# A change to a kernel

A Trainium2 kernel in Tile for eight cores. Each change is traced through the code before it is run; then its result is given, and at the end why.

## The inputs

From the reference program:

~~~python
D_MODEL = 2048
BATCH = 1
SEQ = 256
DEPTH = 1
DIFF_WIDTH = D_MODEL // 2
SB_WIDTH = D_MODEL - DIFF_WIDTH
DIFF_QK_DIM = 64
DIFF_V_DIM = 2 * DIFF_QK_DIM
DIFF_HEADS = DIFF_WIDTH // DIFF_V_DIM
SB_HEAD_DIM = 128
SB_HEADS = SB_WIDTH // SB_HEAD_DIM
D_FF = 4 * D_MODEL
ROPE_THETA = 500000.0
ROPE_FRACTION_DEN = 4
BLOCK_Q = 128
NORM_EPS = 1e-6
NEG_INF = -1e30
PROJ_SPLITS = (
    2 * DIFF_HEADS * DIFF_QK_DIM,
    2 * DIFF_HEADS * DIFF_QK_DIM,
    DIFF_HEADS * DIFF_V_DIM,
    SB_HEADS * SB_HEAD_DIM,
    SB_HEADS * SB_HEAD_DIM,
    SB_HEADS * SB_HEAD_DIM,
)
PROJ_WIDTH = sum(PROJ_SPLITS)
kernel_name = "hymba_diff_stickbreaking_hybrid"
_first_inputs = setup_float32
_narrow_inputs = setup_float32
~~~

The reference program's inputs, by name, type and shape, before any split over the cores:

~~~text
x: bfloat16 [1, 256, 2048]
ln1: bfloat16 [1, 2048]
w_in: bfloat16 [1, 2048, 6144]
lambda_q1: bfloat16 [1, 64]
lambda_k1: bfloat16 [1, 64]
lambda_q2: bfloat16 [1, 64]
lambda_k2: bfloat16 [1, 64]
diff_head_norm: bfloat16 [1, 128]
sb_head_norm: bfloat16 [1, 128]
w_out: bfloat16 [1, 2048, 2048]
ln2: bfloat16 [1, 2048]
w_mlp_in: bfloat16 [1, 2048, 8192]
w_mlp_out: bfloat16 [1, 8192, 2048]
ln_f: bfloat16 [2048]
~~~

## The kernel

This version passes the check below. Lines that stand in the diff are not repeated here, as marked.

~~~python
import math
import numpy as np
import ml_dtypes
import concourse.bass as bass
from concourse import mybir
BF = mybir.dt.bfloat16
F32 = mybir.dt.float32
ACT = mybir.ActivationFunctionType
ALU = mybir.AluOpType
AX = mybir.AxisListType
NEG = -1e30
THETA = 500000.0
def input_shard_spec():
    every = ("core_a", "core_b", "hbm")
    return {
        "x": (None, None, every),
        "ln1": (None, every),
        "ln2": (None, every),
        "w_in": (None, None, every),
        "w_out": (None, None, every),
        "w_mlp_in": (None, None, every),
        "w_mlp_out": (None, every, None),
    }
def _tables():
    i = np.arange(128)
    cols = {}
    parts = []
    def put(name, a):
        start = sum(p.shape[1] for p in parts)
        parts.append(np.asarray(a, np.float32).reshape(128, -1))
        cols[name] = (start, start + parts[-1].shape[1])
    put("ident", np.eye(128))
    perm = np.zeros((128, 128))
    for u in (0, 64):
        for a in range(8):
            perm[u + a + 8, u + a] = 1
            perm[u + a, u + a + 8] = 1
    put("perm", perm)
    put("mdiff", np.where(i[None, :] <= i[:, None], 0.0, NEG))
    put("msb", np.where(i[:, None] < i[None, :], 0.0, NEG))
    put("later", (i[:, None] > i[None, :]) * 1.0)
    inv = THETA ** (-np.arange(0, 16, 2, dtype=np.float64) / 16)
    for t in range(2):
        pos = np.arange(128) + 128 * t
        ang = pos[None, :] * inv[:, None]
        c = np.ones((128, 128))
        s = np.zeros((128, 128))
        for u in (0, 64):
            c[u : u + 8] = np.cos(ang)
            c[u + 8 : u + 16] = np.cos(ang)
            s[u : u + 8] = -np.sin(ang)
            s[u + 8 : u + 16] = np.sin(ang)
        put(f"cos{t}", c)
        put(f"sin{t}", s)
    wide = np.zeros((128, 136))
    wide[i, (i % 16) * 8 + 7] = 1
# ... lines 57 to 62 stand in the diff
    x, w_in, w_out = ins["x"][0], ins["w_in"][0], ins["w_out"][0]
    w1, w2 = ins["w_mlp_in"][0], ins["w_mlp_out"][0]
# ... lines 65 to 70 stand in the diff
        tc.sbuf_pool(name="sb", bufs=1) as sb,
        tc.psum_pool(name="ps", bufs=4) as ps,
        tc.manual_schedule(),
    ):
        def T(name, shape, dt=BF):
            return sb.tile(shape, dt, name=name)
        def acc(name):
            return ps.tile([128, 512], F32, name=name, tag="acc")
        def att(name, dt=F32):
            return ps.tile([128, 512 if dt == F32 else 1024], dt, name=name, tag="att")
        const = T("const", [128, ncol])
        def C(name):
            a, b = cols[name]
            return const[:, a:b]
        ident = C("ident")
        xs = T("xs", [128, 2, 256])
        win = T("win", [128, 16, 768])
        wo = T("wo", [128, 16, 256])
        wm1 = T("wm1", [128, 16, 1024])
        wm2 = T("wm2", [128, 8, 2048])
        vecA = T("vecA", [2, 128])
        vecB = T("vecB", [8, 128])
        lnf = T("lnf", [128, 256])
        paced = []
        def load(dst, src, window=5):
            d = nc.sync.dma_start(out=dst, in_=src)
            if len(paced) >= window:
                tc.add_manual_dep(
                    d.ins,
                    paced[-window].ins.name,
                    mybir.DependencyInfo(mybir.DependencyClass.Sync, mybir.DependencyReason.DATA),
                    reason="bounded queue of weight loads",
# ... lines 103 to 130 stand in the diff
        eps, one = kc[:, 0:1], kc[:, 1:2]
        ones32 = T("ones32", [128, 128], F32)
        nc.vector.memset(ones32[:], 1.0)
        ones16 = T("ones16", [128, 128])
        nc.vector.memset(ones16[:], 1.0)
        ident32 = T("ident32", [128, 128], F32)
        comb32 = T("comb32", [128, 128], F32)
        xsend = [T(f"xsend{t}", [128, 256 + 2 * t]) for t in range(2)]
        xr = [T(f"xr{t}", [128, 8, 256 + 2 * t]) for t in range(2)]
        ssq = T("ssq", [128, 2], F32)
        ssr = T("ssr", [128, 8, 2], F32)
        send = [T(f"send{t}", [128, 8, 128]) for t in range(2)]
        recv = [T(f"recv{t}", [128, 8, 128]) for t in range(2)]
        mixs = [[T(f"mixs{t}{h}", [128, 128]) for h in range(2)] for t in range(2)]
        mixr = [[T(f"mixr{t}{h}", [128, 8, 128]) for h in range(2)] for t in range(2)]
        xgs = [[T(f"xgs{t}{m}", [128, 128]) for m in range(2)] for t in range(2)]
        xgr = [[T(f"xgr{t}{m}", [128, 8, 128]) for m in range(2)] for t in range(2)]
        ress = [T(f"ress{t}", [128, 8, 2, 16]) for t in range(2)]
        resr = [T(f"resr{t}", [128, 8, 2, 16]) for t in range(2)]
        rss = [[T(f"rss{t}{q}", [128, 512]) for q in range(4)] for t in range(2)]
        rsr = [[T(f"rsr{t}{q}", [128, 512]) for q in range(4)] for t in range(2)]
        ys = [T(f"ys{t}", [128, 256]) for t in range(2)]
        yr = [T(f"yr{t}", [128, 8, 256]) for t in range(2)]
        qz = [T(f"qz{t}", [128, 2, 128]) for t in range(2)]
        shared = [*xr, ssr, *recv, *mixr[0], *mixr[1], *xgr[0], *xgr[1], *resr, *rsr[0], *rsr[1], *yr]
        with tc.collective(
            replica_groups=[list(range(8))], shared_outs=[s[:] for s in shared], sems=len(shared)
        ) as cc:
            sem_of = {id(s): cc.sems[n] for n, s in enumerate(shared)}
            def exchange(dst, src, **pattern):
                inc = cc.remote_dma_broadcast_einops(dst[:], src[:], remote_sem=sem_of[id(dst)], **pattern)
                cc.wait_inc(sem_of[id(dst)], inc, acquire=[dst[:]])
            def rsqrt(dst, src, scale, bias):
                nc.scalar.activation(dst, src, ACT.Ln, bias=bias, scale=scale)
                nc.scalar.activation(dst, dst, ACT.Exp, scale=-0.5)
            g1 = T("g1", [128, 2], F32)
            junk = T("junk", [128, 256])
            sc = 128.0**-0.5
            r1c = [T(f"r1c{t}", [128, 2], F32) for t in range(2)]
            r1b = [T(f"r1b{t}", [128, 128], F32) for t in range(2)]
# ... lines 171 to 183 stand in the diff
                        exchange(xr[0], xsend[0], repeat="R p f -> S p R f")
                    nc.scalar.activation(junk[:], xs[:, t], ACT.Square, accum_out=ssq[:, t : t + 1])
                exchange(ssr, ssq, repeat="R p t -> S p R t")
                nc.vector.tensor_copy(ident32[:], ident)
            def stage_x1():
                nc.gpsimd.tensor_copy(xsend[1][:, 256:258], win[:, 12, 0:2])
                exchange_x1()
            def exchange_x1():
                inc = cc.remote_dma_broadcast_einops(
                    xr[1][:, :, 0:256], xsend[1][:, 0:256], remote_sem=sem_of[id(xr[1])], repeat="R p f -> S p R f"
                )
                cc.wait_inc(sem_of[id(xr[1])], inc, acquire=[xr[1][:]])
            def stage_r():
                ss = T("ss", [128, 2], F32)
                nc.vector.tensor_reduce(ss[:], ssr[:].rearrange("p r t -> p t r"), AX.X, ALU.add)
                rsqrt(ss[:], ss[:], 1.0 / 2048, eps)
                p = att("pr1")
                for t in range(2):
                    nc.vector.tensor_copy(r1c[t][:, 0:1], ss[:, t : t + 1])
                    nc.vector.tensor_scalar(r1c[t][:, 1:2], ss[:, t : t + 1], sc, None, ALU.mult)
                    dg = T(f"dg{t}", [128, 128], F32)
                    nc.vector.tensor_scalar(dg[:], ident32[:], ss[:, t : t + 1], None, ALU.mult)
                    yield
                    nc.tensor.matmul(
                        p[:, t * 128 : t * 128 + 128],
                        lhsT=ones32[:],
                        rhs=dg[:],
                        start=(t == 0),
                        stop=True,
                        skip_group_check=True,
                    )
                for t in range(2):
                    nc.scalar.activation(r1b[t][:], p[:, t * 128 : t * 128 + 128], ACT.Copy)
            def stage_fold(t):
                eng = (nc.vector, nc.gpsimd)[t]
                for dst, tab in ((fc[t], f"cos{t}"), (fs_[t], f"sin{t}")):
                    eng.tensor_tensor(dst[:, 128:256], C(tab), r1b[t][:], ALU.mult)
                    eng.tensor_scalar(dst[:, 0:128], dst[:, 128:256], 0.125, None, ALU.mult)
            def proj(t):
                pa, pb = acc(f"ppa{t}"), acc(f"ppb{t}")
                def mm(k, j):
                    dst = (pa if j < 3 else pb)[:, (j % 3) * 128 : (j % 3) * 128 + 128]
                    nc.tensor.matmul(
                        dst,
                        lhsT=win[:, k, j * 128 : j * 128 + 128],
                        rhs=xr[t][:, k // 2, (k % 2) * 128 : (k % 2) * 128 + 128],
                        start=(k == 0 and j in (0, 3)),
                        stop=(k == 15),
                        skip_group_check=True,
                    )
                last = 15 if t == 0 else 12
                for k in range(last):
                    for j in range(6):
                        mm(k, j)
                    yield
                for js in ((0, 1, 2), (3, 4, 5)):
                    for k in range(last, 16):
                        for j in js:
# ... lines 242 to 277 stand in the diff
            lm = T("lm", [128, 8], F32)
            cf = T("cf", [128, 4], F32)
            eps_d = cf[:, 3:4]
            def load_vectors():
                nc.gpsimd.dma_start(out=vecB[0:2, :], in_=ins["ln2"][0].rearrange("(c p) -> c p", p=128))
                nc.gpsimd.dma_start(out=vecB[2:3, :], in_=ins["diff_head_norm"][:, :])
                nc.gpsimd.dma_start(out=vecB[3:4, :], in_=ins["sb_head_norm"][:, :])
                for n, nm in enumerate(("lambda_q1", "lambda_k1", "lambda_q2", "lambda_k2")):
                    nc.gpsimd.dma_start(out=vecB[4 + n : 5 + n, 0:64], in_=ins[nm][:, :])
                for t in range(2):
                    nc.gpsimd.memset(qz[t][:], 0.0)
                    nc.gpsimd.memset(send[t][:], 0.0)
            def stage_gains():
                p = att("pgB")
                nc.tensor.matmul(p[:, 0:8], lhsT=vecB[:], rhs=const[0:8, 0:8], start=True, stop=True)
                nc.vector.tensor_copy(gB[:], p[:, 0:8])
                nc.vector.tensor_scalar(gB[:, 2:3], gB[:, 2:3], 0.8, None, ALU.mult)
                nc.vector.tensor_tensor(lm[:, 0:1], gB[:, 4:5], gB[:, 5:6], ALU.mult)
                nc.vector.tensor_tensor(lm[:, 1:2], gB[:, 6:7], gB[:, 7:8], ALU.mult)
                yield
                p = att("plm")
                nc.tensor.matmul(p[:, 0:2], lhsT=ones32[:], rhs=lm[:, 0:2], start=True, stop=True)
                nc.scalar.activation(lm[:, 2:4], p[:, 0:2], ACT.Exp)
                nc.vector.scalar_tensor_tensor(lm[:, 4:5], lm[:, 3:4], -0.2, lm[:, 2:3], ALU.add, ALU.subtract)
                nc.vector.tensor_scalar(lm[:, 6:7], lm[:, 4:5], -1.0, 1.0, ALU.mult, ALU.max)
                nc.vector.tensor_tensor(lm[:, 6:7], lm[:, 6:7], lm[:, 4:5], ALU.max)
                nc.vector.reciprocal(cf[:, 0:1], lm[:, 6:7])
                nc.vector.tensor_tensor(cf[:, 1:2], lm[:, 4:5], cf[:, 0:1], ALU.mult)
                nc.vector.tensor_tensor(cf[:, 2:3], lm[:, 6:7], lm[:, 6:7], ALU.mult)
                nc.vector.tensor_scalar(cf[:, 3:4], cf[:, 0:1], cf[:, 0:1], 1e-6, ALU.mult, ALU.mult)
# ... lines 308 to 350 stand in the diff
                for u in range(2):
# ... lines 352 to 358 stand in the diff
                        nc.tensor.matmul(
                            dst, lhsT=ident, rhs=C("msb"), start=(kt == 0), stop=False, skip_group_check=True
                        )
                    nc.tensor.matmul(
                        dst, lhsT=got(kt, 4), rhs=qs[:], start=(kt == 0 and t == 1), stop=True, skip_group_check=True
                    )
# ... lines 365 to 380 stand in the diff
                    for kt in range(nk):
                        dst = pd[:, u * n128 + kt * 128 : u * n128 + kt * 128 + 128]
                        if kt == t:
                            nc.tensor.matmul(
                                dst,
                                lhsT=ident,
                                rhs=C("mdiff"),
                                start=(u == 0 and kt == 0),
                                stop=False,
                                skip_group_check=True,
                            )
                        nc.tensor.matmul(
                            dst,
                            lhsT=qz[t][:, u, :],
                            rhs=kr[kt][:],
                            start=(u == 0 and kt == 0 and t == 1),
                            stop=True,
                            skip_group_check=True,
                        )
# ... lines 400 to 409 stand in the diff
                    pd[:, 0 : 2 * n128].rearrange("p (u k) -> p u k", u=2),
                    AX.X,
# ... lines 412 to 421 stand in the diff
                        pd[:, u * n128 : u * n128 + n128],
                        ACT.Exp,
                        bias=sm[:, u : u + 1],
                        accum_out=sm[:, 2 + u : 3 + u],
                    )
                yield
                pss = att(f"pss{t}")
                nc.tensor.matmul(
                    pss[:, 0:n128], lhsT=C("later"), rhs=sp[:], start=True, stop=(t == 0), skip_group_check=True
                )
                if t == 1:
# ... lines 433 to 480 stand in the diff
                def head(h, m):
                    for r in range(8):
                        nc.tensor.matmul(
                            px[m][:, 0:128],
                            lhsT=wo[:, h * 8 + r, m * 128 : m * 128 + 128],
                            rhs=mixr[t][h][:, r, :],
                            start=False,
                            stop=(h == 0 and r == 7),
                        )
                for m in range(2):
                    nc.tensor.matmul(
                        px[m][:, 0:128], lhsT=xs[:, t, m * 128 : m * 128 + 128], rhs=ident, start=True, stop=False
                    )
                    head(1, m)
                yield
# ... lines 496 to 501 stand in the diff
                    exchange(xgr[t][m], xgs[t][m], repeat="R p f -> S p R f")
                    yield
                for m in range(2):
                    nc.vector.tensor_copy(ress[t][:, :, m, :], px[m][:, 0:128].rearrange("p (s t) -> p s t", s=8))
                exchange(resr[t], ress[t], rearrange="R p S m t -> S p R m t")
            uT = [T(f"uT{t}", [128, 8, 128]) for t in range(2)]
            def m1(t):
                for f4 in range(2):
                    p = acc(f"pm1{t}{f4}")
                    for m in range(2):
                        for f in range(4):
                            ff = f4 * 4 + f
                            for r in range(8):
                                nc.tensor.matmul(
                                    p[:, f * 128 : f * 128 + 128],
                                    lhsT=wm1[:, 2 * r + m, ff * 128 : ff * 128 + 128],
                                    rhs=xgr[t][m][:, r, :],
                                    start=(m == 0 and f == 0 and r == 0),
                                    stop=(m == 1 and r == 7),
                                    skip_group_check=True,
                                )
                            if f % 2 == 1:
                                if m == 1 and f == 3:
                                    ru = sb.tile([128, 4, 128], F32, name=f"ru{t}{f4}", tag="ru")
                                    nc.scalar.activation(ru[:].rearrange("p a b -> p (a b)"), p[:], ACT.Relu)
                                    nc.vector.tensor_tensor(uT[t][:, f4 * 4 : f4 * 4 + 4, :], ru[:], ru[:], ALU.mult)
                                yield
            def m2(t):
                for q in range(4):
                    p = acc(f"pm2{t}{q}")
                    for ff in range(8):
                        nc.tensor.matmul(
                            p[:],
                            lhsT=uT[t][:, ff, :],
                            rhs=wm2[:, ff, q * 512 : q * 512 + 512],
                            start=(ff == 0),
                            stop=(ff == 7),
                        )
                        if ff in (1, 3, 5):
                            yield
                    nc.scalar.activation(rss[t][q][:, 0:256], p[:, 0:256], ACT.Copy)
                    nc.vector.tensor_copy(rss[t][q][:, 256:512], p[:, 256:512])
                    exchange(rsr[t][q], rss[t][q], rearrange="R (S t) f -> S (R t) f")
                    yield
            x1f = [T(f"x1f{t}", [128, 256], F32) for t in range(2)]
            fst = T("fst", [128, 16], F32)
            def stage_res(t):
                xc = sb.tile([128, 2, 16, 8], BF, name=f"xc{t}", tag="xc")
                for m in range(2):
                    nc.gpsimd.tensor_copy(xc[:, m], resr[t][:, :, m, :].rearrange("p b t -> p t b"))
                yield
                p = att(f"px1{t}")
                for m in range(2):
                    nc.tensor.matmul(
                        p[:, m * 128 : m * 128 + 128],
                        lhsT=xc[:, m].rearrange("p t b -> p (t b)"),
                        rhs=ident,
                        start=(m == 0),
                        stop=True,
                        skip_group_check=True,
                    )
                nc.vector.tensor_copy(x1f[t][:], p[:, 0:256])
                s = fst[:, 8 * t : 8 * t + 1]
                nc.scalar.activation(junk[:, 0:256], x1f[t][:], ACT.Square, accum_out=s)
                yield
                p = att(f"pv1{t}")
                nc.tensor.matmul(p[:, 0:1], lhsT=comb32[:], rhs=s, start=True, stop=True)
                v = fst[:, 8 * t + 1 : 8 * t + 2]
                nc.vector.tensor_scalar(v, p[:, 0:1], 1.0 / 2048, 1e-6, ALU.mult, ALU.add)
                nc.vector.reciprocal(v, v)
            out_v = out.rearrange("(h r t) (b f) -> h (t b) r f", h=2, r=8, b=8)
            def stage_f(t):
                p = att(f"pf{t}")
                a = cols["wide"][0]
                for b in range(8):
                    nc.tensor.matmul(
                        p[:, 0:256],
                        lhsT=const[:, a + 7 - b : a + 135 - b],
                        rhs=rsr[t][b // 2][:, (b % 2) * 256 : (b % 2) * 256 + 256],
                        start=(b == 0),
                        stop=(b == 7),
                    )
                xf = sb.tile([128, 256], F32, name=f"xf{t}", tag="xf")
                nc.vector.scalar_tensor_tensor(
                    xf[:], p[:, 0:256], fst[:, 8 * t + 1 : 8 * t + 2], x1f[t][:], ALU.mult, ALU.add
                )
                s = fst[:, 8 * t + 2 : 8 * t + 3]
                nc.scalar.activation(junk[:, 0:256], xf[:], ACT.Square, accum_out=s)
                yl = sb.tile([128, 256], F32, name=f"yl{t}", tag="yl")
                nc.vector.tensor_tensor(yl[:], xf[:], lnf[:], ALU.mult)
                yield
                p2 = att(f"pf2{t}")
                nc.tensor.matmul(p2[:, 0:1], lhsT=comb32[:], rhs=s, start=True, stop=True)
                rf = fst[:, 8 * t + 3 : 8 * t + 4]
                rsqrt(rf, p2[:, 0:1], 1.0 / 2048, eps)
                nc.vector.tensor_scalar(ys[t][:], yl[:], rf, None, ALU.mult)
                exchange(yr[t], ys[t], repeat="R p f -> S p R f")
                nc.sync.dma_start(out=out_v[t, :, 0:4], in_=yr[t][:, 0:4])
                (nc.scalar if t else nc.sync).dma_start(out=out_v[t, :, 4:8], in_=yr[t][:, 4:8])
            def run(g, n=10**6):
                for _ in range(n):
# ... lines 603 to 642 stand in the diff
                run(m1a, n)
                run(a1, 1)
            run(m1a, 1)
            run(a1)
            run(m1a, 1)
            run(o1, 1)
            run(m1a, 1)
            run(o1)
            run(m1a)
            run(m1b, 2)
            res0, res1 = stage_res(0), stage_res(1)
            for r in (res0, res1):
                run(r, 1)
                run(m1b, 1)
                run(r, 1)
                run(m1b, 1)
                run(r)
                run(m1b, 1)
            run(m1b)
            run(m2a)
            run(m2b, 3)
            f0, f1 = stage_f(0), stage_f(1)
            run(f0, 1)
            run(m2b, 2)
            run(f0)
            run(m2b)
            run(f1)
~~~

## The check

Each version is built for the chip and then run in the instruction-level simulator with its race detector on. The run must end, and the outputs must be finite and agree with the reference within bounds. A version can fail by a data race, a semaphore race, a deadlock, NaN or inf, wrong values, a read of memory that it has not written, or a refusal by the build. The simulator fills memory that was never written with NaN and refuses most reads of bytes that still belong to an earlier tile. Tile gives a tile its slot at its first write; tiles of one tag take their slots in the order in which the code first writes them, while other ready work may be reordered; a deadlock over slots is found when the kernel is built.

## Change 1, to the kernel above

~~~diff
--- before.py
+++ after.py
@@ -57,6 +57,11 @@
     put("wide", wide)
     put("comb", (i[:, None] // 8 == i[None, :] // 8) * 1.0)
     return np.concatenate(parts, 1).astype(ml_dtypes.bfloat16), cols
+def _slot_table():
+    rows = []
+    for pid in range(8):
+        rows.append([(8 * n + pid) // 6 for n in range(6)] + [((pid * 3 + i) % 4) * 2 for i in range(3)] + [0])
+    return np.asarray(rows, np.int32)
 def kernel(tc, ins, outs):
     nc = tc.nc
     out = outs[0][0]
@@ -65,6 +70,7 @@
     table, cols = _tables()
     ncol = table.shape[1]
     early = cols["sin0"][1]
+    slot_dram = nc.inline_tensor(_slot_table(), name="slot_table")
     const_dram = nc.inline_tensor(table, name="const_table")
     E = mybir.EngineType
     with (
@@ -103,28 +109,47 @@
                 )
             paced.append(d)
         nc.vector.memset(vecB[:], 0.0)
-        nc.scalar.dma_start(out=vecA[:], in_=ins["ln1"][0].rearrange("(c p) -> c p", p=128))
+        nc.scalar.dma_start(out=const[:, 0:128], in_=const_dram[:, 0:128])
         nc.scalar.preload_act_table_set("natural_log_exp_and_others")
         nc.sync.dma_start(out=xs[:], in_=x.rearrange("(t p) c -> p t c", p=128))
-        nc.sync.dma_start(out=const[:, 0:128], in_=const_dram[:, 0:128])
+        nc.sync.dma_start(out=vecA[:], in_=ins["ln1"][0].rearrange("(c p) -> c p", p=128))
         win_v = w_in.rearrange("(k p) c -> p k c", p=128)
         for k in range(16):
-            load(win[:, k], win_v[:, k], 7)
+            load(win[:, k], win_v[:, k], 4 if k < 8 else 7)
         load(const[:, 128:early], const_dram[:, 128:early])
-        wo_v = w_out.rearrange("(k p) c -> p k c", p=128)
-        for a in (8, 0):
-            for k0, k1 in ((0, 3), (3, 6), (6, 8)):
-                load(wo[:, a + k0 : a + k1], wo_v[:, a + k0 : a + k1])
-        load(const[:, early:], const_dram[:, early:])
-        w1_v = w1.rearrange("(k p) c -> p k c", p=128)
-        for k in range(16):
-            load(wm1[:, k, 0:768], w1_v[:, k, 0:768])
-        for k0, k1 in ((0, 3), (3, 6), (6, 9), (9, 12), (12, 14), (14, 16)):
-            load(wm1[:, k0:k1, 768:1024], w1_v[:, k0:k1, 768:1024])
-        w2_v = w2.rearrange("(k p) c -> p k c", p=128)
-        for c0, c1 in ((0, 768), (768, 1536), (1536, 2048)):
-            for k in range(8):
-                load(wm2[:, k, c0:c1], w2_v[:, k, c0:c1])
+        def later_loads():
+            wo_v = w_out.rearrange("(k p) c -> p k c", p=128)
+            for a in (8, 0):
+                for k0, k1 in ((0, 3), (3, 6), (6, 8)):
+                    yield wo[:, a + k0 : a + k1], wo_v[:, a + k0 : a + k1]
+            w1_v = w1.rearrange("(k p) c -> p k c", p=128)
+            for k in (*range(0, 16, 2), *range(1, 16, 2)):
+                yield wm1[:, k, 0:768], w1_v[:, k, 0:768]
+            yield const[:, early:], const_dram[:, early:]
+            for k0, k1 in ((0, 3), (3, 6), (6, 9), (9, 12), (12, 14), (14, 16)):
+                yield wm1[:, k0:k1, 768:1024], w1_v[:, k0:k1, 768:1024]
+            w2_v = w2.rearrange("(k p) c -> p k c", p=128)
+            for c0, c1 in ((0, 768), (768, 1536), (1536, 2048)):
+                for k in range(8):
+                    yield wm2[:, k, c0:c1], w2_v[:, k, c0:c1]
+        rest = later_loads()
+        gate = []
+        def loads(n):
+            for _ in range(n):
+                nxt = next(rest, None)
+                if nxt is None:
+                    return
+                load(*nxt, 4)
+                if gate:
+                    tc.add_manual_dep(
+                        paced[-1].ins,
+                        gate.pop().ins.name,
+                        mybir.DependencyInfo(mybir.DependencyClass.Sync, mybir.DependencyReason.DATA),
+                        reason="let the exchange into the DMA queues first",
+                    )
+        def hold(inst):
+            gate[:] = [inst]
+            return inst
         kc = T("kc", [128, 4], F32)
         nc.vector.memset(kc[:, 0:1], 1e-6)
         nc.vector.memset(kc[:, 1:2], 1.0)
@@ -171,13 +196,18 @@
             fc = [T(f"fc{t}", [128, 256], F32) for t in range(2)]
             fs_ = [T(f"fs{t}", [128, 256], F32) for t in range(2)]
             def stage_x():
-                p = att("pg1")
-                nc.tensor.matmul(p[:, 0:2], lhsT=vecA[:], rhs=const[0:2, 0:2], start=True, stop=True)
-                nc.vector.tensor_copy(g1[:], p[:, 0:2])
+                ptr = [att(f"ptr{t}", BF) for t in range(2)]
                 for t in range(2):
-                    p = att(f"ptr{t}", BF)
                     for m in range(2):
-                        nc.tensor.transpose(p[:, m * 128 : m * 128 + 128], xs[:, t, m * 128 : m * 128 + 128], ident)
+                        nc.tensor.transpose(
+                            ptr[t][:, m * 128 : m * 128 + 128], xs[:, t, m * 128 : m * 128 + 128], ident
+                        )
+                    if t == 0:
+                        p = att("pg1")
+                        nc.tensor.matmul(p[:, 0:2], lhsT=vecA[:], rhs=const[0:2, 0:2], start=True, stop=True)
+                        nc.vector.tensor_copy(g1[:], p[:, 0:2])
+                for t in range(2):
+                    p = ptr[t]
                     nc.vector.tensor_scalar(xsend[t][:, 0:128], p[:, 0:128], g1[:, 0:1], None, ALU.mult)
                     nc.scalar.activation(xsend[t][:, 128:256], p[:, 128:256], ACT.Copy, scale=g1[:, 1:2])
                     if t == 0:
@@ -242,36 +272,34 @@
                             mm(k, j)
                     if js[0] == 0:
                         nc.scalar.activation(
-                            send[t][:, bass.ds(pair_act[0], 2), :],
+                            send[t][:, bass.ds(slots["act"][6], 2), :],
                             pa[:, 0:256].rearrange("p (a n) -> p a n", a=2),
                             ACT.Copy,
                         )
                         nc.scalar.activation(
-                            send[t][:, bass.ds(pair_act[1], 1), :].squeeze(1), pa[:, 256:384], ACT.Copy
+                            send[t][:, bass.ds(slots["act"][7], 1), :].squeeze(1), pa[:, 256:384], ACT.Copy
                         )
                     else:
-                        nc.vector.tensor_copy(send[t][:, bass.ds(pair_dve[0] + 1, 1), :].squeeze(1), pb[:, 0:128])
-                        nc.vector.tensor_copy(
-                            send[t][:, bass.ds(pair_dve[1], 2), :],
-                            pb[:, 128:384].rearrange("p (a n) -> p a n", a=2),
+                        nc.vector.tensor_copy(send[t][:, bass.ds(slots["dve2"][7] + 1, 1), :].squeeze(1), pb[:, 0:128])
+                        hold(
+                            nc.vector.tensor_copy(
+                                send[t][:, bass.ds(slots["dve2"][8], 2), :],
+                                pb[:, 128:384].rearrange("p (a n) -> p a n", a=2),
+                            )
                         )
                     yield
                 exchange(recv[t], send[t], rearrange="R p S f -> S p R f")
-            pair_act, pair_dve = [], []
             slots = {}
-            def registers():
-                def slot(pid, n):
-                    return (((pid + 8 * n) * 43) >> 8) & 7
-                pid = nc.scalar.partition_id()
-                pair_act.extend(nc.scalar.snap(((pid * 3 + i) & 3) * 2) for i in range(2))
-                pid = nc.vector.partition_id()
-                pair_dve.extend(nc.vector.snap(((pid * 3 + i) & 3) * 2) for i in (1, 2))
-                slots["dve"] = {3: nc.vector.snap(slot(pid, 3))}
-                pid = nc.tensor.partition_id()
-                slots["pe"] = {n: nc.tensor.snap(slot(pid, n)) for n in (0, 1, 2, 4, 5)}
-            def registers_pool():
-                pid = nc.gpsimd.partition_id()
-                slots["pool"] = {n: nc.gpsimd.snap((((pid + 8 * n) * 43) >> 8) & 7) for n in (0, 1)}
+            def registers(name, engine, c0, c1):
+                pid = nc.engines[engine].partition_id()
+                _, vals = nc.values_load_multi_w_load_instructions(
+                    slot_dram[bass.ds(pid, 1), c0:c1],
+                    engines=[engine],
+                    min_val=0,
+                    max_val=7 if c1 <= 6 else 6,
+                    skip_runtime_bounds_check_because="every entry of the constant table is in range",
+                )
+                slots[name] = {c0 + n: v for n, v in enumerate(vals)}
             def got(t, s, eng="pe"):
                 return recv[t][:, bass.ds(slots[eng][s], 1), :].squeeze(1)
             gB = T("gB", [128, 8], F32)
@@ -308,43 +336,48 @@
                 nc.vector.tensor_scalar(cf[:, 3:4], cf[:, 3:4], 1e-18, None, ALU.max)
             V = [T(f"V{t}", [128, 2, 128]) for t in range(2)]
             kr = [T(f"kr{t}", [128, 128]) for t in range(2)]
-            def head_norm(t, h, po, gain):
-                sq = T(f"sq{t}{h}", [128, 128])
-                nc.scalar.activation(sq[:], po, ACT.Square)
-                yield
-                pn = att(f"pn{t}{h}")
-                nc.tensor.matmul(pn[:, 0:128], lhsT=ones16[:], rhs=sq[:], start=True, stop=True)
-                o2 = T(f"o2{t}{h}", [128, 128], F32)
-                rr = T(f"rr{t}{h}", [128, 128], F32)
-                rsqrt(rr[:], pn[:, 0:128], 1.0 / 128, eps_d if h == 0 else eps)
-                if h == 0:
-                    fin = T(f"fin{t}", [128, 128], F32)
-                    nc.vector.tensor_scalar(fin[:], pn[:, 0:128], cf[:, 2:3], 3.4e38, ALU.mult, ALU.is_lt)
-                    nc.vector.scalar_tensor_tensor(o2[:], po, gain, fin[:], ALU.mult, ALU.mult)
-                else:
-                    nc.vector.tensor_scalar(o2[:], po, gain, None, ALU.mult)
-                nc.vector.tensor_tensor(mixs[t][h][:], o2[:], rr[:], ALU.mult)
-                exchange(mixr[t][h], mixs[t][h], repeat="R p f -> S p R f")
             def attention(t):
                 nk = t + 1
                 n128 = 128 * nk
+                po = [None, None]
+                def square(h):
+                    sq = T(f"sq{t}{h}", [128, 128])
+                    nc.scalar.activation(sq[:], po[h], ACT.Square)
+                    return sq
+                def head_norm(h, sq, gain):
+                    pn = att(f"pn{t}{h}")
+                    nc.tensor.matmul(pn[:, 0:128], lhsT=ones16[:], rhs=sq[:], start=True, stop=True)
+                    o2 = T(f"o2{t}{h}", [128, 128], F32)
+                    rr = T(f"rr{t}{h}", [128, 128], F32)
+                    rsqrt(rr[:], pn[:, 0:128], 1.0 / 128, eps_d if h == 0 else eps)
+                    if h == 0:
+                        fin = T(f"fin{t}", [128, 128], F32)
+                        nc.vector.tensor_scalar(fin[:], pn[:, 0:128], cf[:, 2:3], 3.4e38, ALU.mult, ALU.is_lt)
+                        nc.vector.scalar_tensor_tensor(o2[:], po[h], gain, fin[:], ALU.mult, ALU.mult)
+                    else:
+                        nc.vector.tensor_scalar(o2[:], po[h], gain, None, ALU.mult)
+                    hold(nc.vector.tensor_tensor(mixs[t][h][:], o2[:], rr[:], ALU.mult))
+                    exchange(mixr[t][h], mixs[t][h], repeat="R p f -> S p R f")
+                qs = T(f"qs{t}", [128, 128])
+                nc.vector.tensor_tensor(qs[:], got(t, 3, "dve"), r1b[t][:], ALU.mult)
                 pr = att(f"prope{t}")
-                for n in range(2):
+                for n in (1, 0):
                     nc.tensor.matmul(
                         pr[:, n * 128 : n * 128 + 128],
                         lhsT=C("perm"),
                         rhs=got(t, n),
-                        start=(n == 0),
+                        start=(n == 1),
                         stop=True,
                         skip_group_check=True,
                     )
-                qs = T(f"qs{t}", [128, 128])
-                nc.vector.tensor_tensor(qs[:], got(t, 3, "dve"), r1b[t][:], ALU.mult)
                 t1 = T(f"t1{t}", [128, 256], F32)
                 t2 = T(f"t2{t}", [128, 256], F32)
                 for n in (1, 0):
                     nc.gpsimd.tensor_tensor(
-                        t2[:, n * 128 : n * 128 + 128], got(t, n, "pool"), fc[t][:, n * 128 : n * 128 + 128], ALU.mult
+                        t2[:, n * 128 : n * 128 + 128],
+                        got(t, n, "pool"),
+                        fc[t][:, n * 128 : n * 128 + 128],
+                        ALU.mult,
                     )
                 nc.vector.tensor_tensor(t1[:], pr[:, 0:256], fs_[t][:], ALU.mult)
                 nc.vector.tensor_tensor(kr[t][:], t1[:, 128:256], t2[:, 128:256], ALU.add)
@@ -352,7 +385,6 @@
                     sl = slice(64 * u, 64 * u + 64)
                     nc.vector.tensor_tensor(qz[t][sl, u, :], t1[sl, 0:128], t2[sl, 0:128], ALU.add)
                 pz = att(f"pz{t}")
-                z = pz[:, 0:n128]
                 for kt in range(nk):
                     dst = pz[:, kt * 128 : kt * 128 + 128]
                     if kt == t:
@@ -365,16 +397,23 @@
                 pv = att(f"pv{t}", BF)
                 for n, s in enumerate((2, 5)):
                     nc.tensor.transpose(pv[:, n * 128 : n * 128 + 128], got(t, s), ident)
-                za = sb.tile([128, 256], F32, name=f"za{t}", tag="za")
-                zl = sb.tile([128, 256], F32, name=f"zl{t}", tag="zl")
-                zp = sb.tile([128, 256], F32, name=f"zp{t}", tag="zp")
-                zn = sb.tile([128, 256], F32, name=f"zn{t}", tag="zn")
+                za = sb.tile([128, 256], F32, name=f"za{t}", tag="za")[:, 0:n128]
+                ze = sb.tile([128, 256], F32, name=f"ze{t}", tag="ze")[:, 0:n128]
+                zl = sb.tile([128, 256], F32, name=f"zl{t}", tag="zl")[:, 0:n128]
+                zp = sb.tile([128, 256], F32, name=f"zp{t}", tag="zp")[:, 0:n128]
+                zn = sb.tile([128, 256], F32, name=f"zn{t}", tag="zn")[:, 0:n128]
+                kts = [slice(kt * 128, kt * 128 + 128) for kt in range(nk)]
                 for kt in range(nk):
-                    s_ = slice(kt * 128, kt * 128 + 128)
-                    nc.scalar.activation(za[:, s_], pz[:, s_], ACT.Abs, scale=r1c[kt][:, 1:2])
-                za, zl, zp, zn = (v[:, 0:n128] for v in (za, zl, zp, zn))
-                nc.scalar.activation(za, za, ACT.Exp, scale=-1.0)
-                nc.scalar.activation(zl, za, ACT.Ln, bias=one)
+                    nc.scalar.activation(za[:, kts[kt]], pz[:, kts[kt]], ACT.Abs, scale=r1c[kt][:, 1:2])
+                nc.scalar.activation(ze, za, ACT.Exp, scale=-1.0)
+                for kt in range(nk):
+                    nc.scalar.activation(zp[:, kts[kt]], pz[:, kts[kt]], ACT.Relu, scale=r1c[kt][:, 1:2])
+                nc.scalar.activation(zl, ze, ACT.Ln, bias=one)
+                nc.scalar.activation(
+                    V[t][:].rearrange("p a b -> p (a b)"), pv[:, 0:256], ACT.Copy, scale=r1c[t][:, 0:1]
+                )
+                nc.gpsimd.tensor_tensor(zn, zp, za, ALU.subtract)
+                nc.gpsimd.tensor_tensor(zn, zn, zl, ALU.subtract)
                 yield
                 pd = att(f"pd{t}")
                 for u in range(2):
@@ -400,10 +439,6 @@
                 sm = T(f"sm{t}", [128, 8], F32)
                 e = T(f"e{t}", [128, 2, n128], F32)
                 sp = T(f"sp{t}", [128, n128])
-                for kt in range(nk):
-                    s_ = slice(kt * 128, kt * 128 + 128)
-                    r = r1c[kt][:, 1:2]
-                    nc.vector.tensor_scalar(zp[:, s_], pz[:, s_], r, 0.0, ALU.mult, ALU.max)
                 nc.vector.tensor_tensor(sp[:], zp, zl, ALU.add)
                 nc.vector.tensor_reduce(
                     sm[:, 0:2],
@@ -412,10 +447,6 @@
                     ALU.max,
                     negate=True,
                 )
-                for kt in range(nk):
-                    s_ = slice(kt * 128, kt * 128 + 128)
-                    r = r1c[kt][:, 1:2]
-                    nc.vector.tensor_scalar(zn[:, s_], pz[:, s_], r, 0.0, ALU.mult, ALU.min)
                 for u in range(2):
                     nc.scalar.activation(
                         e[:, u, :],
@@ -433,48 +464,47 @@
                     nc.tensor.matmul(
                         pss[:, 0:128], lhsT=ones16[:], rhs=sp[:, 128:256], start=False, stop=True, skip_group_check=True
                     )
-                nc.gpsimd.tensor_tensor(zn, zn, zl, ALU.subtract)
                 nc.vector.tensor_tensor(zn, zn, pss[:, 0:n128], ALU.subtract)
                 at = T(f"at{t}", [128, n128])
                 nc.scalar.activation(at[:], zn, ACT.Exp)
-                nc.vector.tensor_scalar(
-                    V[t][:].rearrange("p a b -> p (a b)"), pv[:, 0:256], r1c[t][:, 0:1], None, ALU.mult
-                )
                 nc.vector.reciprocal(sm[:, 4:6], sm[:, 2:4])
                 nc.vector.tensor_tensor(sm[:, 6:8], sm[:, 4:6], cf[:, 0:2], ALU.mult)
                 nc.vector.tensor_scalar(e[:, 1, :], e[:, 1, :], sm[:, 7:8], None, ALU.mult)
                 w = T(f"w{t}", [128, n128])
                 nc.vector.scalar_tensor_tensor(w[:], e[:, 0, :], sm[:, 6:7], e[:, 1, :], ALU.mult, ALU.add)
                 yield
-                po1 = att(f"po{t}1")
+                p1_ = att(f"po{t}1")
+                po[1] = p1_[:, 0:128]
                 for kt in range(nk):
                     nc.tensor.matmul(
-                        po1[:, 0:128],
+                        po[1],
                         lhsT=V[kt][:, 1, :],
                         rhs=at[:, kt * 128 : kt * 128 + 128],
                         start=(kt == 0),
                         stop=(kt == nk - 1),
                     )
-                hn1 = head_norm(t, 1, po1[:, 0:128], gB[:, 3:4])
-                next(hn1)
+                sq1 = square(1)
+                yield
                 pw = att(f"pw{t}", BF)
                 wT = T(f"wT{t}", [128, n128])
                 for kt in range(nk):
                     nc.tensor.transpose(pw[:, kt * 128 : kt * 128 + 128], w[:, kt * 128 : kt * 128 + 128], ident)
                 nc.vector.tensor_copy(wT[:], pw[:, 0:n128])
-                yield
-                for _ in hn1:
-                    pass
-                po0 = att(f"po{t}0")
+                head_norm(1, sq1, gB[:, 3:4])
+                yield
+                p0_ = att(f"po{t}0")
+                po[0] = p0_[:, 0:128]
                 for kt in range(nk):
                     nc.tensor.matmul(
-                        po0[:, 0:128],
+                        po[0],
                         lhsT=V[kt][:, 0, :],
                         rhs=wT[:, kt * 128 : kt * 128 + 128],
                         start=(kt == 0),
                         stop=(kt == nk - 1),
                     )
-                yield from head_norm(t, 0, po0[:, 0:128], gB[:, 2:3])
+                sq0 = square(0)
+                yield
+                head_norm(0, sq0, gB[:, 2:3])
                 yield
             def stage_o(t):
                 px = [acc(f"px{t}{m}") for m in range(2)]
@@ -496,6 +526,7 @@
                 for m in range(2):
                     head(0, m)
                     if m == 0:
+                        gate[:] = []
                         nc.vector.tensor_scalar(xgs[t][0][:], px[m][:, 0:128], gB[:, 0:1], None, ALU.mult)
                     else:
                         nc.scalar.activation(xgs[t][1][:], px[m][:, 0:128], ACT.Copy, scale=gB[:, 1:2])
@@ -603,40 +634,50 @@
                     if next(g, StopIteration) is StopIteration:
                         return
             stage_x()
-            registers_pool()
             load_vectors()
-            registers()
+            registers("pool", E.Pool, 0, 2)
+            registers("act", E.Activation, 6, 9)
+            registers("dve", E.DVE, 3, 4)
+            registers("dve2", E.DVE, 6, 9)
             p0, p1 = proj(0), proj(1)
             run(p0, 4)
+            registers("pe", E.PE, 0, 6)
             rs = stage_r()
             run(rs, 1)
-            run(p0, 1)
+            run(p0, 2)
             run(rs)
-            stage_x1()
-            run(p0, 5)
+            run(p0, 3)
             gains = stage_gains()
             run(gains, 1)
-            run(p0, 2)
+            run(p0, 1)
             run(gains)
+            stage_x1()
             run(p0)
+            loads(9)
             stage_fold(0)
+            a0, a1 = attention(0), attention(1)
+            run(p1, 4)
+            for n in (2, 0, 3, 0):
+                run(a0, 1)
+                run(p1, n)
+            run(a0, 1)
+            loads(2)
+            run(p1, 1)
+            run(a0)
+            loads(2)
+            run(p1)
+            loads(4)
+            stage_fold(1)
             nc.gpsimd.dma_start(
                 out=lnf[:],
                 in_=ins["ln_f"].rearrange("(b f) -> b f", b=8).unsqueeze(0).to_broadcast([16, 8, 256]),
             )
-            nc.gpsimd.tensor_copy(comb32[:], C("comb"))
-            a0, a1 = attention(0), attention(1)
-            run(p1, 4)
-            for n in (2, 2, 2, 1, 1, 1):
-                run(a0, 1)
-                run(p1, n)
-            run(a0)
-            stage_fold(1)
-            run(p1)
             o0, o1 = stage_o(0), stage_o(1)
             run(o0, 1)
             run(a1, 1)
             run(o0)
+            loads(100)
+            nc.gpsimd.tensor_copy(comb32[:], C("comb"))
             run(a1, 2)
             m1a, m1b, m2a, m2b = m1(0), m1(1), m2(0), m2(1)
             for n in (1, 1, 1):
~~~

### Trace

1. Hunks in diff order.
 - `_slot_table`: 8 rows of 10 int32, put in DRAM as `slot_dram`.
 - Setup loads: `const[:, 0:128]` moves to the scalar queue and `vecA` to sync. The `win` window becomes 4 for k below 8. All later weight loads move into a generator `later_loads`, drained by `loads(n)` with window 4 and a `gate`.
 - `stage_x`: both `ptr` tiles (tag `att`) are taken first; `pg1` is written between the transposes.
 - `proj`: slot indices come from `slots`; the last copy is held as gate.
 - `registers`: register loads from `slot_dram`, replacing arithmetic on the partition id.
 - `attention`: `head_norm` split; `ze` added; Relu and the V copy move to ScalarE; `zn` is formed on GpSimd.
 - `stage_o`: clears the gate.
 - Driver: new positions for `loads`, `stage_fold(1)`, `comb32` and the register loads.

2. Slot table. The row for pid is `[(8 * n + pid) // 6 for n in range(6)]`, then `((pid * 3 + i) % 4) * 2` for i = 0..2, then 0. For pid 0, the columns are 0,1,2,4,5,6 | 0,2,4 | 0. For pid 3: 0,1,3,4,5,7 | 2,4,6 | 0. For pid 7: 1,2,3,5,6,7 | 2,4,6 | 0. The old form `((pid + 8*n) * 43) >> 8` gives 47*43 >> 8 = 7 for pid 7, n 5, the same value. Old `pair_act[0], [1]` had i = 0, 1, now columns 6 and 7. Old `pair_dve` had i = 1, 2, now 7 and 8. The maximum index is `slots["dve2"][7] + 1` = 7, and `bass.ds(6, 2)` reaches 7. All lie within the 8 slots of `send`.

3. Are the register names set before use? `registers("act", E.Activation, 6, 9)`, `"dve"` (column 3), `"dve2"` (6..8) and `"pool"` (0, 1) precede `run(p0, 4)`, and proj's copies come only in the last `run(p0)`. `"pe"` holds 0..5, with attention using 0, 1, 2, 4, 5. It is set after `run(p0, 4)`, before `a0` starts. Each key exists by its first lookup.

4. `stage_x`: the `att` tag has 4 banks. First writes are ptr0, pg1, ptr1: three live tiles. ptr0 needs g1, which needs only the `pg1` matmul; that matmul waits for `vecA` and `const[0:2, 0:2]`, both loaded above. No cycle. The transposes and pg1 sit in separate banks, since a bank is 2 KiB and each att tile is exactly one (512 fp32 or 1024 bf16).

5. Attention slots. For t = 0 the order of first writes is prope, pz, pv, pd, pss, po1, pw, pn1, po0, pn0. pd takes a fifth slot once prope is read by `t1`, before the first yield. pss needs pz released: its readers are now `Abs` and `Relu`, both before that yield. po1 needs pv, read by the V copy. pw needs pd, read by the reduce and the Exp. pn1 needs pss, read by the `zn` subtract; po0 needs po1, whose last reader `o2` lies in `head_norm(1, ...)`, before po0. No wait turns back on itself.

6. New arithmetic. Previously zn = min(z,0) − zl. Now zn = relu(z) − |z| − zl, and relu(z) − |z| = min(z,0). The scale r1c is positive and the same in both. `za` is no longer overwritten by Exp, since `ze` takes it, so the GpSimd subtract reads |z|. GpSimd operands zp, za, zl, zn are all SBUF; the Trainium skill's PSUM page forbids it only PSUM. `pv` is read by ScalarE with a per-partition scale, and ScalarE may read PSUM in any dtype.

7. Gate. `hold` records an instruction already traced, and `loads` adds an edge from the new load to it. The held copies (`send`, then `mixs`) do not depend on any load that is traced later, so an edge from a later load to an earlier instruction makes no cycle here. `gate[:] = []` in `stage_o` only drops an unused edge.

8. Which loads precede which readers? `later_loads` yields, in order: items 1-6 `wo`; items 7-22 `wm1[:, k, 0:768]` for 16 k; item 23 `const[:, early:]`; 24-29 the rest of `wm1`; 30-53 `wm2`. The driver draws `loads(9)` (1-9), `loads(2)` (10-11), `loads(2)` (12-13), `loads(4)` (14-17), then `stage_fold(1)`, `stage_o`, and only then `loads(100)` (18-53).
 `wo`: items 1-6 are traced before `o0`; closed. `wm1` and `wm2`: m1 and m2 run after `loads(100)`; closed. `comb32`: `nc.gpsimd.tensor_copy(comb32[:], C("comb"))` stands after `loads(100)`; closed.

9. What lies in `const[:, early:]`? `early = cols["sin0"][1]`. The table order is ident, perm, mdiff, msb, later, then for t = 0 `cos0`, `sin0`, for t = 1 `cos1`, `sin1`, then wide, comb. Each of the first seven is 128 wide, so sin0 is columns 768..896 and early = 896. `cos1` is 896..1024 and `sin1` 1024..1152. Both are at or past `early`, so only item 23 brings them.

10. Does anything read them before item 23? `stage_fold(1)` runs `eng.tensor_tensor(dst[:, 128:256], C(tab), r1b[t][:], ALU.mult)` with eng = `nc.gpsimd` and tab = `cos1`, then `sin1`. It is called after 17 items have been drawn; item 23 comes in the later `loads(100)`. `stage_fold(0)` needs columns 640..896, loaded by `load(const[:, 128:early], ...)`; that one is sound.
 Could another printed line write columns 896..1152 earlier? The const writers are `const[:, 0:128]`, `const[:, 128:early]` and item 23. Neither of the first two covers them, and item 23 is drawn too late. In the version before, `load(const[:, early:], ...)` stood in the setup, ahead of every stage, so the fold had a writer before it.

11. Can ordering machinery rescue it? Dependencies are drawn in the order the code traces accesses. The fold is traced first, so the later load gets a write-after-read edge: it waits for the GpSimd read, not the reverse. That makes the early read certain and also removes a race between the two. It is no deadlock, because the fold needs only `r1b[1]`, made in `stage_r`.

12. Consequence: the bytes at const columns 896..1152 were never written when GpSimd multiplies by them. The simulator holds NaN there. `fc[1]` and `fs_[1]` would become NaN, then `t1`, `t2`, `kr[1]` and `qz[1]` for query tile 1, then the diff scores and the output.

13. Weighing: every slot, semaphore and operand check closed. The one fault is `stage_fold(1)` reading `cos1`/`sin1` while their load is item 23 and only 17 have been drawn. It holds on all cores and all schedules. The forecast is a failure by a read of unwritten memory, with NaN in the output as its downstream form if the read itself is let through.

Verdict before the run: it reads memory that it has not written, or goes out of bounds (chance of passing: 3 in 100).

### Result

The version read memory that it had not written, or went out of bounds.

~~~text
concourse.bass_interp.WorkerFailure: Worker process crashed during simulation: 1 (exit code 1), 2 (exit code 1), 3 (exit code 1), 4 (exit code 1), 5 (exit code 1), 6 (exit code 1), 7 (exit code 1), 8 (exit code 1)
Worker 1 raised RuntimeError: Attempt to read data for sbuf tensor const_102 (id: 6) accessed memory that's uninitialized
(The other workers' errors are in this exception's `raised`, and on stderr.)
~~~

## Trying a fix

Steps 8 to 12 found it: the uninitialized tensor `const_102` is `const`, whose `cos1` and `sin1` await item 23 when `stage_fold(1)` reads them after 17 draws. The repair must load them before that read; yielding them as item 7 keeps the gated order and the driver.

~~~diff
--- before.py
+++ after.py
@@ -123,8 +123,8 @@
                 for k0, k1 in ((0, 3), (3, 6), (6, 8)):
                     yield wo[:, a + k0 : a + k1], wo_v[:, a + k0 : a + k1]
+            yield const[:, early:], const_dram[:, early:]
             w1_v = w1.rearrange("(k p) c -> p k c", p=128)
             for k in (*range(0, 16, 2), *range(1, 16, 2)):
                 yield wm1[:, k, 0:768], w1_v[:, k, 0:768]
-            yield const[:, early:], const_dram[:, early:]
             for k0, k1 in ((0, 3), (3, 6), (6, 9), (9, 12), (12, 14), (14, 16)):
                 yield wm1[:, k0:k1, 768:1024], w1_v[:, k0:k1, 768:1024]
~~~

Item 7 falls within `loads(9)`, so `stage_fold(1)` is traced after its writer and waits for it. That load waits only on earlier loads and, through item 1, on the held `send[0]` copy, none of which needs the fold. The count of loads and the space stay the same, and `wide` and `comb` still precede their readers. The remaining risk is a later fault in the rewritten attention or register loads that the crash hid. Chance of passing: 88 in 100.

The patched version passed the check.

The run confirms that a load drawn before `stage_fold(1)` gives the fold its writer; the patched version was not run on a chip. The patch cures the fault. It gives up the late place of `wide` and `comb`, which now come early too, and moves each `wm1[:, k, 0:768]` piece back by one. Setting `early` to `cols["sin1"][1]`, so that the setup load brings `cos1` and `sin1`, is another place to mend (not run). No run tested the change's other hunks alone.

## Why change 1 failed

A reader gets its data only from a load traced before it; one traced later waits for the read instead. The message names the tensor but no instruction. Of the printed readers of the columns from `early` on, only `stage_fold(1)` is traced before item 23: the `comb32` copy and the reads of `wide` in `stage_f` come after `loads(100)`. The pass of the version that differs only in the place of that load bears this out.

A chip would be harmed too (not run): GpSimd would multiply by leftover SBUF bytes.

The trace in hindsight. Steps 8 to 10 decided it, and their counts recompute correctly.

Step 5 is false. It says "pd takes a fifth slot once prope is read", but prope, pz and pv precede it, so pd is the fourth of four. If the slots pass on in the order of first writes, its chain is shifted by one: pss follows prope, not "pss needs pz"; po1 follows pz, not pv; pw follows pv, not pd; pn1 follows pd, not pss; po0 follows pss, not "po0 needs po1". The conclusion stands.

Step 12's NaN path was not run, because the read was refused first. The slot doubts were settled when the kernel was built; the patched version's pass settles the register doubts for the simulator only.

To carry over. When loads become a generator drained in counted batches, number the pieces and check, for each reader of a table slice, that the piece holding its columns is drawn before the reader is traced.
